# A change to a kernel

A Trainium2 kernel in raw Bass. Each change is traced through the code before it is run; then its result is given, and at the end why.

## The inputs

From the reference program:

~~~python
D_MODEL = 1024
BATCH = 1
SEQ = 512
DEPTH = 2
GRID_W = 64
CTX_LEN = 256
HEAD_DIM = 64
ROPE_BASE = 10000.0
EPS = 1e-6
NEG_INF = -1e30
ATTN_SCALE = HEAD_DIM ** -0.5
Q_BLOCK = 128
CHUNK = 128
A_GROUPS = 4
A_GROUP_DIM = 128
A_WIDTH = A_GROUPS * A_GROUP_DIM
B_HEADS = 4
B_QK_WIDTH = 2 * B_HEADS * HEAD_DIM
B_V_DIM = 2 * HEAD_DIM
B_V_WIDTH = B_HEADS * B_V_DIM
KV_START = 2 * A_WIDTH + B_QK_WIDTH
EVEN_IN = 2 * A_WIDTH + 2 * B_QK_WIDTH + B_V_WIDTH
EVEN_OUT = A_WIDTH + B_V_WIDTH
C_HEADS = 16
C_KV_HEADS = 4
C_GROUP = C_HEADS // C_KV_HEADS
WINDOW = 128
C_Q_WIDTH = C_HEADS * HEAD_DIM
C_KV_WIDTH = C_KV_HEADS * HEAD_DIM
C_IN = C_Q_WIDTH + 2 * C_KV_WIDTH
FFN_HIDDEN = ((8 * D_MODEL + 3 * 256 - 1) // (3 * 256)) * 256
N_EVEN = (DEPTH + 1) // 2
N_ODD = DEPTH // 2
ALPHA = (2 * DEPTH) ** 0.25
BETA = (8 * DEPTH) ** -0.25
LN_EPS = 1e-6
D_FF = ((math.ceil(8 * D_MODEL / 3) + 255) // 256) * 256
RWKV_HEAD = 64
D_A = 3 * D_MODEL // 4
H_A = D_A // RWKV_HEAD
def setup_inputs(seed=0):
    out = dict(first_inputs(seed))
    for name, value in second_inputs(seed + 1).items():
        if name != "x":
            out[name + "_2"] = value
    return out
def setup_inputs(seed=0):
    import zlib
    import numpy as np
    out = dict(_drawn_inputs(seed))
    spreads = {}
    factors = {'norm1_g': 8.0,
     'norm2_g': 6.718,
     'sgu_b': 3.604,
     'diff_lq1': 200.0,
     'diff_lk1': 4.423,
     'diff_lq2': 4.447,
     'diff_subln_g': 8.0,
     'odd_sink': 8.0,
     'final_g': 2.812,
     'ctx_2': 14.806,
     'ada_b_2': 5.44,
     'ev_w2_2': 8.0,
     'ev_a0_2': 8.0,
     'ev_a2_2': 6.339,
     'ev_k_k_2': 170.932,
     'ev_k_a_2': 6.936,
     'ev_r_k_2': 3.054,
     'ev_lnx_g_2': 200.0,
     'ev_lnx_b_2': 200.0,
     'ev_pool_scale_2': 37.187,
     'od_rpb_2': 64.0}
    for name, (base, spread) in spreads.items():
        noise = np.random.default_rng([zlib.crc32(name.encode()), seed]).standard_normal(out[name].shape)
        drawn = base * np.exp(spread * noise) if base else spread * noise
        out[name] = __import__('jax').numpy.asarray(drawn.astype(out[name].dtype))
    for name, factor in factors.items():
        out[name] = (out[name] * factor).astype(out[name].dtype)
    return out
~~~

## The kernel

This version passes the check below. Parts that the changes do not touch are left out, as marked.

~~~python
import math
from contextlib import ExitStack
import concourse.bass as bass
from concourse import mybir
F32 = mybir.dt.float32
F32R = mybir.dt.float32r
ALU = mybir.AluOpType
ACT = mybir.ActivationFunctionType
AX = mybir.AxisListType
P = 128
D = 1024
KC = D // P
# ... lines 13 to 18 left out
HALF = FC // 2
# ... lines 20 to 25 left out
ALPHA = 4 ** 0.25
# ... lines 27 to 62 left out
    def sem(self, name):
        s = self.k.nc.alloc_semaphore(f"{self.name}_{self.k.stage_no}_{name}", num=self.ids.pop(0))
        self.mine.append(s)
        return s
# ... lines 67 to 91 left out
        before = self.base[stage][slot] + sum(1 for e in pattern[:j] if e[0] == slot)
        return slot, before, sum(1 for e in pattern if e[0] == slot)
# ... lines 94 to 124 left out
        slot, before, per = self.count(self.at, j)
# ... lines 126 to 130 left out
        slot, before, per = self.count(self.at, j)
        eng.wait_ge(self.used[slot], per * i + before + 1)
class Split:
    def __init__(self, k, st, slots, width=KC * P):
        self.k, self.slots = k, slots
        self.high = st.sb("high", [P, slots, width], F32R)
        self.low = st.sb("low", [P, slots, width], F32R)
# ... lines 138 to 142 left out
    def write_high(self, act, i, j, base=0):
        feed = self.k.feed
        slot, before, per = feed.count(feed.at, j)
# ... lines 146 to 148 left out
        act.activation(self.high[:, j % self.slots, 0:w], feed.ring[:, slot, 0:w], ACT.Copy).then_inc(self.high_ready, 1)
    def write_low(self, pool, i, j, base=0):
        feed = self.k.feed
        slot, before, per = feed.count(feed.at, j)
        w = feed.plan[feed.at][2][j][1].shape[2]
        pool.wait_ge(self.high_ready, self.entry(i, j, base) + 1)
        pool.tensor_tensor(self.low[:, j % self.slots, 0:w], feed.ring[:, slot, 0:w],
                           self.high[:, j % self.slots, 0:w].bitcast(F32), ALU.subtract).then_inc(feed.used[slot], 1)
    def wait(self, pe, i, j):
        feed = self.k.feed
        slot, before, per = feed.count(feed.at, j)
# ... lines 160 to 168 left out
class VectorProducts:
# ... lines 170 to 173 left out
    def scalar(self, act):
        act.wait_ge(self.zeroed, 1)
        for s, name in enumerate(self.names):
            ins = act.activation(self.vec[:, :, s], col(self.k, name, 0, KC), ACT.Silu)
        ins.then_inc(self.vec_ready, 1)
# ... lines 179 to 202 left out
class SideModulation:
    def __init__(self, k, st, names, groups=6 * D // 512, bank=6, at=0):
# ... lines 205 to 220 left out
    def copy_by_scalar(self, act, group):
# ... lines 222 to 224 left out
        act.activation(self.rows[:, :], self.acc, ACT.Copy).then_inc(self.rows_copied, 1)
# ... lines 226 to 241 left out
def program(nc, io, out):
# ... lines 243 to 246 left out
    with ExitStack() as ctx:
# ... lines 248 to 256 left out
        k.ps = ctx.enter_context(nc.psum_tensor("ps", [P, 8, 512], F32))
# ... lines 258 to 336 left out
class channel_mixer(mixer):
    def __init__(self, k, tokens):
        self.k, self.tokens = k, tokens
    def __enter__(self):
        k = self.k
        self.stack = ExitStack()
        whole, crossed = [P, KC, self.tokens], [P, 3, 4, self.tokens // 2]
# ... lines 344 to 348 left out
        k.hn, k.cross = (highs[0], lows[0]), (highs[1], lows[1])
# ... lines 350 to 363 left out
def weight_plan(io):
# ... lines 365 to 368 left out
    def ffn(g, u, d):
        pairs = d[:, :, 0:(HALF - 1) * P].rearrange("(h q n) p (c w) -> h c q p n w", h=2, q=2, w=2 * P)
        singles = d.rearrange("(h n) p (c w) -> h c p n w", h=2, w=P)
        def down(m):
            if m >= 2 * (PHASES - 1):
                return singles[m - 2 * (PHASES - 1), HALF - 1]
            half, chunks = divmod(m // 2, HALF // 2)
# ... lines 376 to 428 left out
        norm = rms_stream(k, st, TOK, "mixer", 0, bank=5, r=3)
# ... lines 430 to 494 left out
def place_bias(k, sp, c):
    left = GRID_W - 16
    padded = k.padded.rearrange("(h r) c -> h r c", h=16)
    for half in range(2):
        for r in range(8):
            dst = k.bias_table[:, half, r, c, :, :]
            sp.dma_start(dst, padded[:, 7 - r:15 - r, left + 7 - 8 * half - c:left + 39 - 8 * half - c]).then_inc(k.bias_sem, 16)
# ... lines 502 to 505 left out
class StreamSums:
    def __init__(self, k, st, tokens, bank, updated, base, squares=None, per=1):
        self.per = per
        self.k, self.tokens, self.bank, self.updated, self.base, self.sq = k, tokens, bank, updated, base, squares
        self.squared, self.summed = st.sem("stream_squared"), st.sem("stream_summed")
    def scalar(self, act, c):
        act.wait_ge(self.updated, self.base + self.per * (c + 1))
        if c >= len(self.sq):
            act.wait_ge(self.summed, c - len(self.sq) + 1)
        act.activation(self.sq[c % len(self.sq)], self.k.h[:, c, 0:self.tokens], ACT.Square).then_inc(self.squared, 1)
# ... lines 516 to 523 left out
class TokenSums:
# ... lines 525 to 528 left out
        self.high, self.low = st.sb("factor_high", [P, self.q], F32R), st.sb("factor_low", [P, self.q], F32R)
    def build(self, act):
        act.activation(self.pick[:, :, :], self.k.ones[:, :].unsqueeze(1).to_broadcast([P, 4, P]), ACT.Copy, scale=0.0)
        act.drain()
        for i in range(4):
            rows = slice(32 * i, 32 * i + 32)
            ins = act.activation(self.pick[rows, i, :], self.k.ones[rows, :], ACT.Copy, scale=1.0 / 32)
        ins.then_inc(self.picks_ready, 1)
# ... lines 537 to 556 left out
class NormedStream:
    crosses = False
    def __init__(self, k, st, tokens, scale_at, shift_at, gain, offset=None, kept=False, context=False, by_columns=False,
                 squares=None, root_stays=False, rooted=False, bank=6, r=2, vectors=None):
        self.rooted = rooted
        self.k, self.tokens, self.normed = k, tokens, LAT if context else tokens
# ... lines 563 to 567 left out
        self.sq = st.sb("norm_sq", [P, 4, tokens if self.crosses else TOK]) if squares is None else squares
# ... lines 569 to 576 left out
        self.high_ready, self.low_ready, self.low_pool = st.sem("norm_stream_high"), st.sem("norm_stream_low"), st.sem("norm_low_pool")
        self.by_pool = () if by_columns else (2, 4, 6)
# ... lines 579 to 590 left out
    def wait(self, pe, c):
        if c in self.by_pool:
            pe.wait_ge(self.low_pool, self.by_pool.index(c) + 1)
        else:
            pe.wait_ge(self.low_ready, c + 1 - sum(1 for e in self.by_pool if e < c))
    def after_split(self, pool):
        pool.wait_ge(self.split_ready, 1)
    def gpsimd(self, pool, only=None):
        k, n = self.k, self.tokens
        for c in self.by_pool if only is None else (only,):
            pool.wait_ge(self.high_ready, c + 1)
            pool.tensor_tensor(k.hn[1][:, c, 0:n], self.sq[:, c % 4, 0:n], k.hn[0][:, c, 0:n].bitcast(F32),
                               ALU.subtract).then_inc(self.low_pool, 1)
    def tensor(self, pe):
        n = self.normed
        if self.offset is not None:
            pe.wait_ge(self.mean_split, 1)
            self.sums.spread(pe, self.root).then_inc(self.mean_spread, 1)
            for c in range(KC):
                pe.wait_ge(self.squared, c + 1)
                self.sums.add(pe, self.bank, self.sq[:, c % 4, 0:n], c == 0, c == KC - 1).then_inc(self.summed, 1)
        pe.wait_ge(self.split_ready, 1)
        self.sums.spread(pe, self.root).then_inc(self.spread, 1)
    def squares(self, act):
        n = self.normed
        for c in range(KC):
# ... lines 617 to 619 left out
            act.activation(self.sq[:, c % 4, 0:n], self.k.h[:, c, 0:n], ACT.Square).then_inc(self.squared, 1)
# ... lines 621 to 630 left out
    def high(self, act, chunks=range(KC)):
        k = self.k
        for c in chunks:
# ... lines 634 to 636 left out
            for a, b, s in spans(self.tokens):
# ... lines 638 to 643 left out
                for to, part in pieces:
                    ins = act.activation(to, part, ACT.Identity, bias=self.shifts[:, c, s:s + 1])
            if self.by_columns or c in self.by_pool:
                act.drain()
                slot = 2 + c % 2 if self.by_columns else c % 4
                ins = act.activation(k.hn[0][:, c, 0:self.tokens], self.sq[:, slot, 0:self.tokens], ACT.Copy)
            ins.then_inc(self.high_ready, 1)
    def slot(self, c):
        return c % 2 if self.by_columns else c % 4
    def low(self, dve, c):
        k = self.k
        dve.wait_ge(self.high_ready, c + 1)
        if self.by_columns:
            n = self.tokens
            dve.tensor_tensor(k.hn[1][:, c, 0:n], self.sq[:, 2 + c % 2, 0:n], k.hn[0][:, c, 0:n].bitcast(F32),
                              ALU.subtract).then_inc(self.low_ready, 1)
            return
        for a, b, s in spans(self.tokens):
            ins = dve.scalar_tensor_tensor(out=k.hn[1][:, c, a:b], in0=self.sq[:, c % 4, a:b], scalar=self.shifts[:, c, s:s + 1],
                                           in1=k.hn[0][:, c, a:b].bitcast(F32), op0=ALU.add, op1=ALU.subtract)
        ins.then_inc(self.low_ready, 1)
    def scale(self, dve, c):
        if c - 4 in self.by_pool:
            dve.wait_ge(self.low_pool, self.by_pool.index(c - 4) + 1)
        elif c >= 4 and self.by_pool:
            dve.drain()
        for a, b, s in spans(self.tokens):
            dst, src, gain = self.sq[:, self.slot(c), a:b], self.k.h[:, c, a:b], self.gains[:, c, s:s + 1]
            if b > self.normed:
                ins = dve.tensor_scalar(dst, src, gain, None, ALU.mult)
            else:
                ins = dve.scalar_tensor_tensor(out=dst, in0=src, scalar=gain, in1=self.root[:, a:b], op0=ALU.mult, op1=ALU.mult)
        ins.then_inc(self.scaled, 1)
# ... lines 677 to 737 left out
    def keep(self, dve):
# ... lines 739 to 743 left out
        if self.context:
            ins = dve.tensor_scalar(k.h[:, :, n:TOK], k.h[:, :, n:TOK], ALPHA, None, ALU.mult)
        for c in range(KC if self.offset is not None else 0):
            ins = dve.tensor_scalar(k.h[:, c, 0:n], k.h[:, c, 0:n], self.keeps[:, 1, c:c + 1], None, ALU.add)
        ins.then_inc(self.keep_done, 1)
        dve.drain()
def rms_stream(k, st, tokens, which, layer, kind=NormedStream, **more):
    scale_at, shift_at, gain = (1, 0, "norm1") if which == "mixer" else (4, 3, "norm2")
    return kind(k, st, tokens, scale_at, shift_at, col(k, gain, layer * KC, KC), **more)
def layer_stream(k, st, tokens, which, n, kind=NormedStream, **more):
# ... lines 754 to 758 left out
        for low in range(2):
# ... lines 760 to 781 left out
def layer_norm(k, tokens, which, bank):
    with ExitStack() as k.tmp, Stage(k, "layernorm") as st:
        sums = TokenSums(k, st, tokens)
        sq = st.sb("sq", [P, 4, TOK])
# ... lines 786 to 794 left out
        def _(pe):
            pe.wait_ge(mean_split, 1)
            sums.spread(pe, mean).then_inc(mean_spread, 1)
            for c in range(KC):
                pe.wait_ge(squared, c + 1)
                sums.add(pe, 1, sq[:, c % 4, 0:tokens], c == 0, c == KC - 1).then_inc(summed, 1)
# ... lines 801 to 803 left out
        def _(act):
            sums.build(act)
            for c in range(KC):
# ... lines 807 to 809 left out
                act.activation(sq[:, c % 4, 0:tokens], k.h[:, c, 0:tokens], ACT.Square).then_inc(squared, 1)
# ... lines 811 to 830 left out
def tile_products(k, pe, i, j, dst, src, tokens, split=None, chunks=range(KC), first=True, last=True, between=None):
# ... lines 832 to 874 left out
def project_out(k, tokens, gate_at, squares, restore=False):
    with ExitStack() as k.tmp, Stage(k, "project") as st:
# ... lines 877 to 880 left out
        sq = st.sb("sq", [P, 2, tokens]) if squares else None
# ... lines 882 to 894 left out
        def _(act):
            split.write_high(act, 0, 0)
            for c in range(KC):
                act.activation(mixed[0][:, c, :], k.mo[:, c, 0:tokens], ACT.Copy).then_inc(high_ready, 1)
# ... lines 899 to 907 left out
        def _(pe):
# ... lines 909 to 916 left out
            for c in range(KC):
# ... lines 918 to 921 left out
                if c:
                    first_tile(c - 1, split.low, mixed[0])
            first_tile(KC - 1, split.low, mixed[0])
# ... lines 925 to 936 left out
        def _(dve):
            split.write_low(dve, 0, 0)
            for c in range(KC):
                dve.wait_ge(high_ready, c + 1)
                dve.tensor_tensor(mixed[1][:, c, :], k.mo[:, c, 0:tokens], mixed[0][:, c, :].bitcast(F32),
                                  ALU.subtract).then_inc(low_ready, 1)
# ... lines 943 to 949 left out
def residual(k, dve, tokens, gate_at, n, r):
    for a, b, s in spans(tokens):
        hs = k.h[:, bass.ds(n, 1), a:b].rearrange("p a t -> p (a t)")
        ins = dve.scalar_tensor_tensor(out=hs, in0=region(k, r)[:, a:b], scalar=k.mod[:, bass.ds(n + gate_at * KC, 1), s],
                                       in1=hs, op0=ALU.mult, op1=ALU.add)
    return ins
# ... lines 956 to 990 left out
PLAIN = 2
PHASES = FC // 2
def pair_chunk(n):
    paired = HALF - 1
    half, chunk = divmod(n, paired) if n < 2 * paired else (n - 2 * paired, paired)
    return HALF * half + chunk
def operand_order():
    order = [(name, n) for n in range(PLAIN) for name in ("a11", "a12", "a21", "a22")]
    order += [("a11", PLAIN), ("a12", PLAIN)]
    for n in range(PLAIN, FC):
# ... lines 1001 to 1003 left out
        order += [("a22", n), ("s4", n)]
        order += [("down", 2 * (n - PLAIN)), ("down", 2 * (n - PLAIN) + 1)]
# ... lines 1006 to 1012 left out
OPERAND_AT = {name: e for e, name in enumerate(OPERANDS)}
PRODUCTS = [(name, n) for name, n in OPERANDS if name != "down" and n >= PLAIN]
PRODUCT_AT = {name: p for p, name in enumerate(PRODUCTS)}
TAKEN_AT = {name: e for e, name in enumerate(name for name in PRODUCTS if name[0] != "a11")}
FEED_TILES = list(dict.fromkeys(operand_tile(name, n) for name, n in OPERANDS))
FEED_AT = {tile: j for j, tile in enumerate(FEED_TILES)}
class CrossedStream(NormedStream):
    crosses = True
    def __init__(self, k, st, tokens, *more, fourth=None, scratch=None, **named):
# ... lines 1022 to 1027 stand in the diff
    def second_half(self):
        return [(max(a, self.half), b, s) for a, b, s in spans(self.tokens)]
    def values(self, name, c):
        h, n = self.half, self.tokens
        if name in ("t1", "t2", "t3"):
            j = int(name[1]) - 1
            return tuple(x[:, j, c, :] for x in self.k.cross)
        row, cols = {"b11": (c, slice(0, h)), "t4": (c, slice(h, n)), "b21": (c + 4, slice(0, h)), "b22": (c + 4, slice(h, n))}[name]
        return tuple(x[:, row, cols] for x in self.k.hn)
    def prepare(self, dve):
        super().prepare(dve)
        dve.drain()
        dve.tensor_tensor(self.step_shifts[:, :, :], self.shifts[:, 4:8, :], self.shifts[:, 0:4, :], ALU.subtract)
        dve.tensor_tensor(self.context_shifts[:, :], self.shifts[:, 0:4, 1], self.shifts[:, 0:4, 0], ALU.subtract)
# ... lines 1042 to 1048 stand in the diff
        dve.drain()
        for a, b, s in self.second_half():
            if s:
                dve.scalar_tensor_tensor(out=t1[:, a - h:b - h], in0=upper[:, a:b], scalar=self.context_shifts[:, c:c + 1],
                                         in1=upper[:, a - h:b - h], op0=ALU.add, op1=ALU.subtract)
            else:
                dve.tensor_tensor(t1[:, a - h:b - h], upper[:, a:b], upper[:, a - h:b - h], ALU.subtract)
        for a, b, s in self.second_half():
            step, op = (self.shifts[:, c, s:s + 1], ALU.subtract) if shifted else (self.step_shifts[:, c, s:s + 1], ALU.add)
# ... lines 1058 to 1082 stand in the diff
        high, low = (x[:, 0:4, self.half:self.tokens] for x in self.k.hn)
        pool.tensor_tensor(low, self.fourth[:, :, :], high.bitcast(F32), ALU.subtract).then_inc(self.fourth_low, 1)
    def keep_scale(self, dve, c):
        k, n = self.k, self.normed
        dve.scalar_tensor_tensor(out=k.h[:, c, 0:n], in0=k.h[:, c, 0:n], scalar=self.keeps[:, 0, c:c + 1],
                                 in1=self.root, op0=ALU.mult, op1=ALU.mult).then_inc(self.keep_scaled, 1)
    def keep_shift(self, act, c):
        k, n = self.k, self.normed
        act.wait_ge(self.keep_scaled, c + 1)
        act.activation(k.h[:, c, 0:n], k.h[:, c, 0:n], ACT.Identity, bias=self.keeps[:, 1, c:c + 1]).then_inc(self.keep_shifted, 1)
class Operands:
    SLOTS = 6
    def __init__(self, k, st):
        self.k = k
        self.high, self.low = (st.sb(name, [P, self.SLOTS, 512], F32R) for name in ("high", "low"))
# ... lines 1098 to 1100 left out
    def raw(self, name, n):
# ... lines 1102 to 1105 left out
        else:
            second = name in ("a12", "a22")
        return self.k.ring[:, slot, 512 * second:512 * second + 512]
    def source(self, name, n):
        return self.sums[:, int(name[1]) - 1, :] if name[0] == "s" else self.raw(name, n)
    def wait_raw(self, eng, name, n):
        slot, before, _ = self.k.feed.count(self.k.feed.at, FEED_AT[operand_tile(name, n)])
        eng.wait_ge(self.k.feed.landed[slot], 16 * (before + 1))
    def write_high(self, act, e):
# ... lines 1115 to 1119 left out
        if name[0] == "s":
            act.wait_ge(self.sums_ready, 4 * (n - PLAIN) + int(name[1]))
        else:
            self.wait_raw(act, name, n)
        act.activation(self.high[:, e % self.SLOTS, :], self.source(name, n), ACT.Copy).then_inc(self.high_ready, 1)
    def write_low(self, pool, e):
# ... lines 1126 to 1128 left out
        pool.tensor_tensor(self.low[:, slot, :], self.source(name, n), self.high[:, slot, :].bitcast(F32), ALU.subtract).then_inc(self.low_ready, 1)
# ... lines 1130 to 1132 left out
        else:
            last = name == "a22" or name == "a12" and n < PLAIN or name == "s4" and n == PLAIN
# ... lines 1135 to 1138 left out
    def add_first_two(self, dve, n):
        self.wait_raw(dve, "a11", n)
        self.wait_raw(dve, "a22", n)
        if n > PLAIN:
            dve.wait_ge(self.low_ready, OPERAND_AT["s3", n - 1] + 1)
        dve.tensor_tensor(self.sums[:, 0, :], self.raw("a21", n), self.raw("a22", n), ALU.add).then_inc(self.sums_ready, 1)
        dve.drain()
        dve.tensor_tensor(self.sums[:, 1, :], self.sums[:, 0, :], self.raw("a11", n), ALU.subtract).then_inc(self.sums_ready, 1)
    def add_last_two(self, dve, n):
        dve.tensor_tensor(self.sums[:, 2, :], self.raw("a11", n), self.raw("a21", n), ALU.subtract).then_inc(self.sums_ready, 1)
        if n > PLAIN:
            dve.wait_ge(self.low_ready, OPERAND_AT["s4", n - 1] + 1)
        dve.drain()
        dve.tensor_tensor(self.sums[:, 3, :], self.raw("a12", n), self.sums[:, 1, :], ALU.subtract).then_inc(self.sums_ready, 1)
# ... lines 1153 to 1159 left out
    def wait_product(self, eng, name, n):
        eng.wait_ge(self.products, OPERAND_AT[name, n] + 1)
def feed_forward(k, tokens, gate_at, squares, stream, next_c=None, next_bias=None):
    feed, side = k.feed, k.side
    H = tokens // 2
    UNITS = 2 if tokens == TOK else 1
    PER = KC * UNITS
    with ExitStack() as k.tmp, Stage(k, "feed") as st:
        operands, table = Operands(k, st), st.sb("table", [P, 1])
# ... lines 1169 to 1172 left out
        with ExitStack() as front:
            rest = k.tmp
            with ExitStack() as k.tmp:
                fourth = st.sb("norm_fourth", [P, 4, H])
            k.tmp = front
            norm = stream(st, vectors=vectors, fourth=fourth, scratch=upper[:, :])
# ... lines 1179 to 1192 left out
        def hidden(n, low):
            return hid[:, (n + 1) % 3, low, :]
# ... lines 1195 to 1200 left out
        def later_banks(n):
            return (6,) if norm.kept and n == PLAIN else (4, 5, 6)
# ... lines 1203 to 1254 left out
        def _(pe):
# ... lines 1256 to 1259 left out
            def opening():
# ... lines 1261 to 1269 left out
                for b, names in ((0, ("a11", "a12")), (2, ("a21", "a22"))):
                    for part, name in enumerate(names):
                        slot = OPERAND_AT[name, 0] % operands.SLOTS
                        for j in range(4):
                            c = 4 * part + j
                            norm.wait(pe, c)
                            for half in range(2):
                                mm = pe.matmul(k.ps[:, b + half, 0:H], operands.high[:, slot, P * j:P * j + P],
                                               k.hn[1][:, c, H * half:H * half + H], start=False, stop=c == KC - 1)
                        mm.then_inc(operands.products, 1)
                side_pair(1)
            def plain(n):
                for b, names in ((0, ("a11", "a12")), (2, ("a21", "a22"))):
                    pe.wait_ge(multiplied if b else gated, n)
                    for part, name in enumerate(names):
                        slot = operands.wait(pe, OPERAND_AT[name, n])
                        for j in range(4):
                            c, cols = 4 * part + j, slice(P * j, P * j + P)
                            high, low = operands.high[:, slot, cols], operands.low[:, slot, cols]
                            for half in range(2):
                                dst, at = k.ps[:, b + half, 0:H], slice(H * half, H * half + H)
                                pe.matmul(dst, high, k.hn[0][:, c, at], start=c == 0, stop=False)
                                pe.matmul(dst, high, k.hn[1][:, c, at], start=False, stop=False)
                                mm = pe.matmul(dst, low, k.hn[0][:, c, at], start=False, stop=c == KC - 1)
                        mm.then_inc(operands.products, 1)
                    side_pair(2 * n + b // 2)
            def product(name, n, values):
                p = PRODUCT_AT[name, n]
                if p < 4:
                    pe.wait_ge(gated if p < 2 else multiplied, PLAIN)
                else:
                    before, m = PRODUCTS[p - 4]
                    if name in ("s2", "s1") and n > PLAIN:
                        pe.wait_ge(y_free, PER // 2 * (n - 1 - PLAIN) + last_unit(n - 1, 0 if name == "s2" else 1) + 1)
                    elif before == "a11":
                        pe.wait_ge(s1_ready, m - PLAIN + 1)
# ... lines 1306 to 1309 left out
                for c in range(4):
                    cols = slice(c * P, (c + 1) * P)
                    high, low = operands.high[:, slot, cols], operands.low[:, slot, cols]
# ... lines 1313 to 1315 left out
                    mm = pe.matmul(dst, low, vh, start=False, stop=c == 3)
                mm.then_inc(operands.products, 1)
            def unit_products(phase, u, chunks):
                t, a, b = unit_columns(u)
                dst = unit_bank(phase, u, b - a)
                for i in chunks:
                    entry, at = down_operand(phase, t, i)
                    slot = operands.wait(pe, OPERAND_AT["down", entry])
                    high, low = operands.high[:, slot, at:at + P], operands.low[:, slot, at:at + P]
# ... lines 1325 to 1327 left out
                    mm = pe.matmul(dst, low, values[0], start=False, stop=i == 1)
# ... lines 1329 to 1332 left out
            def down(phase, units):
# ... lines 1334 to 1337 left out
                else:
                    n = PLAIN + 2 * phase + (1 if units[0] else 0)
                    if n < FC - 1:
                        pe.wait_ge(s1_ready, n - PLAIN + 2)
                    wait_taken(pe, *(("a12", n + 1) if n < FC - 1 else ("s3", n)))
                    if n > PLAIN:
                        pe.wait_ge(y_free, PER // 2 * (n - PLAIN))
# ... lines 1345 to 1365 left out
            for n in range(1, PLAIN):
                plain(n)
            product("a11", PLAIN, "b11")
            product("a12", PLAIN, "b21")
            pe.wait_ge(norm.cross_low, 4)
            for n in range(PLAIN, FC):
                product("s2", n, "t2")
                product("s1", n, "t1")
                product("s3", n, "t3")
# ... lines 1375 to 1378 left out
                if n == PLAIN:
                    pe.wait_ge(norm.fourth_low, 1)
                product("a22", n, "t4")
                product("s4", n, "b22")
                if n == (PLAIN + 1 if norm.kept else PLAIN):
# ... lines 1384 to 1389 left out
        def _(act):
            def following(name, n):
                operands.write_high(act, OPERAND_AT[name, n] + operands.SLOTS)
            def plain_gate(n):
                operands.wait_product(act, "a12", n)
                act.activation(halves(gate(n)), k.ps[:, 0:2, 0:H], ACT.Silu).then_inc(gated, 1)
            def first_copy(n):
                operands.wait_product(act, "a11", n)
                if n > PLAIN:
                    wait_taken(act, "s2", n - 1)
                act.activation(s1[:, :], bank("a11", n), ACT.Copy).then_inc(s1_ready, 1)
                following("a11", n)
                following("a12", n)
# ... lines 1403 to 1409 stand in the diff
                    operands.wait_product(act, "down", 4 * ((n - 3) // 2) + 3)
                act.activation(hidden(n, 0), gate(n), ACT.Copy).then_inc(hid_high_ready, 1)
            def keep_some(n, part):
                if norm.kept and n < PLAIN + 2:
                    norm.keep_shift(act, 4 * (n - PLAIN) + part)
            def side_tiles(m):
                for tile in range(2 * m, 2 * m + 2) if next_c else ():
                    side.issue(act, side.at, 0, only=tile)
            operands.write_high(act, 0)
            operands.write_high(act, 1)
# ... lines 1420 to 1425 left out
            side_tiles(1)
            following("a11", 0)
            plain_gate(0)
            following("a12", 0)
            following("a21", 0)
            norm.high_cross(act, 0)
            following("a22", 0)
            side_tiles(2)
            norm.high_cross(act, 1)
            following("a11", 1)
            following("a12", 1)
            side_tiles(3)
# ... lines 1438 to 1450 stand in the diff
                following("s1", n)
                keep_some(n, 0)
                following("s3", n)
                keep_some(n, 1)
                if n < FC - 1:
                    first_copy(n + 1)
                    side_tiles(3 + n)
                keep_some(n, 2)
                following("a22", n)
                following("s4", n)
# ... lines 1461 to 1463 left out
                for j in range(2):
                    following("down", 2 * (n - PLAIN) + j)
            put_hidden(FC - 1)
# ... lines 1467 to 1471 left out
        def _(dve):
            def lower_left(n):
                operands.wait_product(dve, "a12", n)
                dve.wait_ge(s1_ready, n - PLAIN + 1)
                dve.tensor_tensor(gate(n)[:, 0:H], s1[:, :], bank("a12", n), ALU.add).then_inc(taken, 1)
            def plain_multiply(n):
                operands.wait_product(dve, "a22", n)
                dve.wait_ge(gated, n + 1)
                g = halves(gate(n))
                dve.tensor_tensor(g, g, k.ps[:, 2:4, 0:H], ALU.mult).then_inc(multiplied, 1)
            def residual_unit(phase, u):
# ... lines 1483 to 1487 left out
                for lo, hi, s in spans(tokens):
                    lo, hi = max(a, lo), min(b, hi)
                    if lo < hi:
                        hs = k.h[:, t, lo:hi]
                        ins = dve.scalar_tensor_tensor(out=hs, in0=src[:, lo - a:hi - a], scalar=k.mod[:, t + gate_at * KC, s:s + 1],
                                                       in1=hs, op0=ALU.mult, op1=ALU.add)
                ins.then_inc(y_free, 1)
# ... lines 1495 to 1497 left out
            def put_low(n):
                dve.wait_ge(hid_high_ready, n + 1)
                dve.tensor_tensor(hidden(n, 1), gate(n), hidden(n, 0).bitcast(F32), ALU.subtract).then_inc(hid_low_ready, 1)
            def keep_some(n, part):
                if norm.kept and n < PLAIN + 2:
                    norm.keep_scale(dve, 4 * (n - PLAIN) + part)
                    if n == PLAIN + 1 and part == 3:
                        dve.drain()
                        dve.sem_inc(norm.root_free, 1)
            if next_c:
                sm.products.clear(dve)
            norm.vector(dve)
            norm.cross(dve, 0)
            plain_multiply(0)
            norm.cross(dve, 1)
            if next_c:
                sm.take(dve, 0)
            norm.cross(dve, 2)
# ... lines 1516 to 1527 stand in the diff
                operands.wait_product(dve, "s2", n)
                dve.tensor_tensor(u2[:, :], s1[:, :], bank("s2", n), ALU.add).then_inc(taken, 1)
                dve.drain()
                keep_some(n, 0)
                operands.wait_product(dve, "s1", n)
                dve.tensor_tensor(gate(n)[:, second], u2[:, :], bank("s1", n), ALU.add).then_inc(taken, 1)
                dve.drain()
                keep_some(n, 1)
                operands.wait_product(dve, "s3", n)
# ... lines 1537 to 1542 left out
                operands.wait_product(dve, "a22", n)
                dve.tensor_tensor(upper[:, first], upper[:, first], bank("a22", n), ALU.add).then_inc(taken, 1)
# ... lines 1545 to 1561 left out
            put_low(FC - 1)
# ... lines 1563 to 1573 left out
def project_in(k, name, work, slots, q_tokens, rope=False, more=None, stream=None):
# ... lines 1575 to 1582 left out
    with ExitStack() as k.tmp, Stage(k, name) as st:
        split = Split(k, st, slots)
        norm = stream(st) if stream else None
# ... lines 1586 to 1658 left out
        def _(act):
# ... lines 1660 to 1670 left out
            for n, (kind, tiles, first) in enumerate(work):
                last = entries[n] + len(tiles) - 1
                if kind == "v":
                    if norm and norm.kept and not groups:
                        act.wait_ge(norm.keep_done, 1)
                    for t in range(T):
# ... lines 1677 to 1681 left out
                        act.activation(k.v[:, t, P * first:P * (first + len(tiles))], k.ps[:, bank, 0:P * len(tiles)],
                                       ACT.Copy).then_inc(values_copied, 1)
                    groups += 1
                    refill(n)
                else:
# ... lines 1687 to 1692 left out
                    act.activation(dst[:, 0:tokens], src, ACT.Copy, scale=scale).then_inc(feature_copied, 1)
# ... lines 1694 to 1713 left out
class PairAttention:
# ... lines 1715 to 1741 left out
        before = 2 if self.narrow else 1
# ... lines 1743 to 1785 left out
    def prepare(self, dve, n, s, parts, bound=HUGE):
# ... lines 1787 to 1789 left out
        for m, (a, b, added) in enumerate(parts):
            last = m == len(parts) - 1
            least = self.negmax[:, n % 2, s:s + 1] if last else self.least[:, n % 2, s:s + 1]
            ins = dve.tensor_tensor_reduce(self.scores[:, s, self.lead + a:self.lead + b], self.score_area(n, s)[:, a:b], added,
                                           -1.0, bound, ALU.add, ALU.min, least)
            if last:
                ins.then_inc(self.max_ready, 1)
# ... lines 1797 to 1810 left out
    def scalar(self, act):
# ... lines 1812 to 1819 left out
        def copy(n, s):
# ... lines 1821 to 1824 left out
            act.activation(self.turned[:, n % 2, s, 0:P * len(steps[n]["blocks"])], area, ACT.Copy).then_inc(self.turned_ready, 1)
# ... lines 1826 to 1840 left out
def gating_mlp(k):
    nc, feed = k.nc, k.feed
    T, G = TOK // P, 4
    with Stage(k, "gating") as st:
        split = Split(k, st, 5)
        norm = rms_stream(k, st, TOK, "mixer", 0, rooted=True, r=3, squares=k.mo[:, 0:4, :])
# ... lines 1847 to 1929 left out
        def _(dve):
            norm.vector(dve)
            for t in range(T):
# ... lines 1933 to 1936 left out
                for g in range(G):
                    ins = dve.bn_aggr(mv[:, t, g, :], stats[:, t, g, :])
            ins.then_inc(var_ready, 1)
# ... lines 1940 to 1942 left out
            for g in range(G):
                for t in range(T):
                    part = v[:, t, g * P:(g + 1) * P]
                    ins = dve.tensor_scalar(part, part, mv[:, t, g, 0:1], rstd[:, t, g:g + 1], ALU.subtract, ALU.mult)
                ins.then_inc(normed, 1)
# ... lines 1948 to 1958 left out
def diff_attention(k):
    H, T = 4, TOK // P
    N = H * T
    FIRST = 2 * KC
    with Stage(k, "diff") as st:
# ... lines 1964 to 2007 left out
        def _(pe):
            def scores(n):
# ... lines 2010 to 2014 left out
                for at, (a, b) in enumerate(u["keys"]):
                    for s in range(2):
                        half = slice(64 * s, 64 * s + 64)
# ... lines 2018 to 2061 left out
        def _(act):
# ... lines 2063 to 2070 left out
            def copy(n):
# ... lines 2072 to 2074 left out
                act.activation(turned[:, n % 2, 0:units[n]["n"]], region(k, 2, units[n]["n"]), ACT.Copy).then_inc(turned_ready, 1)
# ... lines 2076 to 2088 left out
            for h in range(H):
                act.wait_ge(head_turned, h + 1)
                act.activation(k.mo[:, 4 + h, :], region(k, h % 2), ACT.Copy, scale=gain[:, :]).then_inc(head_read, 1)
# ... lines 2092 to 2234 left out
        for half in range(2):
# ... lines 2236 to 2239 left out
def neighbourhood_attention(k):
    LEFT = {0: [(128, 256), (64, 128)], 1: [(128, 384)], 2: [(256, 512)], 3: [(384, 512), (0, 64)]}
    AT, WIDTH = (256, 0, 0, 448), (192, 256, 256, 192)
    with Stage(k, "neighbour") as st:
# ... lines 2244 to 2274 left out
        def _(pool):
            def mask_bias(pair, s):
# ... lines 2277 to 2279 left out
                raw = raw_bias[:, s, :].rearrange("p (r j c) -> p j r c", r=8, j=4)
# ... lines 2281 to 2327 left out
def shift_mix(dve, dst, raw, own, before, after):
    for op in range(3):
        for a, n, off in ((0, LAT, 1), (LAT, CTX, LAT + 2)):
            d = dst[:, a:a + n]
            if op == 0:
                ins = dve.tensor_scalar(d, raw[:, off:off + n], own, None, ALU.mult)
            else:
                o = off - 1 if op == 1 else off + 1
                ins = dve.scalar_tensor_tensor(out=d, in0=raw[:, o:o + n], scalar=before if op == 1 else after, in1=d,
# ... lines 2337 to 2340 left out
RAWW = TOK + 3
# ... lines 2342 to 2344 left out
def lora_and_pooling(k):
    feed = k.feed
    wide_high, wide_low, _ = k.lora
    with Stage(k, "lora") as st:
# ... lines 2349 to 2357 left out
        raw = lora_raw(k)
# ... lines 2359 to 2376 left out
        def _(pool):
# ... lines 2378 to 2382 left out
            pool.memset(raw[:, :, :], 0.0).then_inc(zeroed, 1)
# ... lines 2384 to 2404 left out
        def _(act):
# ... lines 2406 to 2410 left out
            for at, j in enumerate(LORA_ORDER):
                if at == 4:
                    act.wait_ge(mixed, 2)
                    act.activation(wd, wd, ACT.Tanh)
                    act.activation(wide_high[:, 1, :], ad, ACT.Copy).then_inc(high_ready, 1)
                    act.drain()
                    act.activation(wide_high[:, 0, :], wd, ACT.Copy).then_inc(high_ready, 1)
# ... lines 2418 to 2423 left out
                for a, n, off in (((0, LAT, 1), (LAT, CTX, LAT + 2)) if j < 3 else seqs):
                    dst = raw[:, j, off:off + n] if j < 3 else pads[0][:, j - 3, off:off + n]
                    ins = act.activation(dst, region(k, at % 4)[:, a:a + n], ACT.Copy)
                ins.then_inc(copied, 1)
        @st.block.vector
        def _(dve):
# ... lines 2430 to 2453 left out
            for a, n, off in seqs:
                ins = dve.tensor_tensor(pooled[:, :, a:a + n], pooled[:, :, a:a + n], pads[0][:, :, off:off + n], ALU.subtract)
            ins.then_inc(pooled_ready, 1)
            for j, dst in enumerate((wd, ad)):
                dve.wait_ge(copied, j + 3)
                shift_mix(dve, dst, raw[:, j, :], own[:, j:j + 1], mu(0, j), mu(1, j)).then_inc(mixed, 1)
# ... lines 2460 to 2463 left out
QT = TOK // 4
# ... lines 2465 to 2494 left out
def rwkv_in(k):
# ... lines 2496 to 2498 left out
    with Stage(k, "rwkv_in") as st:
        split = Split(k, st, 4)
        sums = HeadSums(k, st)
        raw = st.sb("raw", [P, 3, RAWW])
        mix, unit = st.sb("mix", [P, 2, 3, TOK]), st.sb("unit", [P, 2, TOK])
        sq, root = st.sb("sq", [P, TOK]), st.sb("root", [P, QT])
# ... lines 2505 to 2530 left out
        def _(pool):
            st.clear_last(pool)
            sums.clear(pool)
            for e in range(1, 3 * PAIRS):
                split.write_low(pool, 0, e)
                if e == 1:
                    for at in (0, LAT + 1, TOK + 2):
                        ins = pool.memset(raw[:, :, at:at + 1], 0.0)
                    ins.then_inc(padded, 1)
        @st.block.tensor
        def _(pe):
# ... lines 2542 to 2544 left out
            def add_squares(i):
# ... lines 2546 to 2550 left out
                sums.quarters(pe, 6, sq).then_inc(summed, 1)
# ... lines 2552 to 2569 left out
        def _(act):
# ... lines 2571 to 2579 left out
            for i in range(PAIRS):
                for m in range(3):
# ... lines 2582 to 2590 left out
                    act.activation(raw[:, m, LAT + 2:TOK + 2], region(k, t % 3)[:, LAT:TOK], ACT.Copy).then_inc(copied, 1)
# ... lines 2592 to 2642 left out
def rwkv_pairs(k):
# ... lines 2644 to 2646 left out
    GR = NCH // 2
# ... lines 2648 to 2652 left out
    with Stage(k, "rwkv") as st:
# ... lines 2654 to 2680 left out
        t1, root = st.sb("t1", [P, TOK]), st.sb("root", [P, QT])
        S = {n: st.sem(n) for n in (
            "constants", "par_landed", "own_ready", "wa_landed", "landed", "val_even", "val_odd", "prep_done",
            "decay_done", "decay_ready", "decay_free", "a_done", "a_ready", "lin_ready", "cum_ready", "exp_ready", "op_done",
            "v_turned", "v_copied", "l_done", "lt_ready", "turn_done", "turn_copied",
            "ct_ready", "xd_first", "g_done", "g_copied", "u_done", "x_ready", "join_even", "join_odd",
            "state_ready", "z_done", "z_copied", "sa_done", "sa_copied", "ds_done", "y_done",
# ... lines 2688 to 2734 left out
        def _(pool):
            st.clear_last(pool)
            sums.clear(pool)
            def low_weights(j):
                pool.wait_ge(S["wa_high_ready"], j + 1)
                pool.tensor_tensor(wa_low[:, j % 2, :], wa[:, :], wa_high[:, j % 2, :].bitcast(F32), ALU.subtract).then_inc(S["wa_split"], 1)
# ... lines 2741 to 2756 left out
            def add_bonus(e):
                pool.wait_ge(S["affine_done"], e + 1)
                pool.wait_ge(S["bonus_ready"], e + 1)
                pool.tensor_tensor(k.mo[:, e, :], k.mo[:, e, :], t1[:, :], ALU.add).then_inc(S["added"], 1)
# ... lines 2761 to 2780 left out
            def recur(i):
                j = i + 1
                if j < PAIRS:
                    for c in range(2):
# ... lines 2785 to 2790 left out
                        pool.tensor_tensor(xd[:, d, gs, :], ident2[:, :].unsqueeze(1).to_broadcast([P, GR, RC]), ct[:, d, gs, :],
                                           ALU.subtract).then_inc(S["xd_first"], 1)
# ... lines 2793 to 2805 left out
        def _(pe):
# ... lines 2807 to 2862 left out
            def variance(e):
                pe.wait_ge(S["y_copied"], e + 1)
                sums.quarters(pe, 4, t1).then_inc(S["var_done"], 1)
# ... lines 2866 to 3032 left out
        def _(act):
            def split_weights(j):
# ... lines 3035 to 3037 left out
                act.activation(wa_high[:, j % 2, :], wa[:, :], ACT.Copy).then_inc(S["wa_high_ready"], 1)
            def half_bias(j, n):
                return halves_of[:, j, n:n + 1]
            def tanh_decay(j, d):
# ... lines 3042 to 3047 left out
                act.activation(decay, decay, ACT.Copy, scale=0.5, bias=0.5).then_inc(S["decay_ready"], 1)
# ... lines 3049 to 3064 left out
            def copy_g(i, l, c):
# ... lines 3066 to 3069 left out
                act.activation(flat(g[:, d, gs, :]), k.ps[:, c, 0:GR * 32], ACT.Copy).then_inc(S["g_copied"], 1)
            def copy_join(i, c):
# ... lines 3072 to 3074 left out
                act.activation(flat(g[:, d, gs, :]), k.ps[:, c, 0:GR * 32], ACT.Copy).then_inc(S["g_copied"], 1)
            def join(i, c):
                d, gs = COMBOS[c]
                act.wait_ge(S["u_done"], 20 * i + 16 + c + 1)
                for h in range(2):
                    qs = QUADS[2 * h + d]
                    ins = act.activation(xd[qs, d, gs, 32 - 32 * d:64 - 32 * d], k.ps[qs, c, GR * 32:GR * 64].rearrange("p (n c) -> p n c", c=32),
                                         ACT.Copy, scale=-1.0)
                ins.then_inc(S["join_odd"], 1)
            def square_y(e):
                act.wait_ge(S["y_done"], e + 1)
                act.activation(t1[:, :], R2, ACT.Square)
                act.activation(k.mo[:, e, :], R2, ACT.Copy).then_inc(S["y_copied"], 1)
# ... lines 3088 to 3140 left out
            def copy_values(j, part):
                act.wait_ge(S["v_turned"], 2 * j + part + 1)
                lo, hi = ((0, 8), (8, 12))[part]
                act.activation(flat(vt[:, j % 2, lo:hi, :]), k.ps[:, 7, 0:(hi - lo) * RC], ACT.Copy).then_inc(S["v_copied"], 1)
            def copy_turned(j, w):
                u, d = divmod(w, 2)
                act.wait_ge(S["turn_done"], 12 * j + w + 1)
                act.activation(turned[:, d, 2 * u:2 * u + 2, :, :].rearrange("p n b c -> p (n b c)"), k.ps[:, 7, 0:4 * RC],
                               ACT.Copy).then_inc(S["turn_copied"], 1)
            def recur(i):
                j = i + 1
                for s in range(NCH):
                    if i >= 0:
                        for d in range(2):
                            act.wait_ge(S["z_done"], 24 * i + (2 * s + d + 1))
                            act.activation(zs[:, d, :], k.ps[:, d, 0:64], ACT.Copy).then_inc(S["z_copied"], 1)
# ... lines 3157 to 3176 left out
        def _(dve):
# ... lines 3178 to 3231 left out
            def join(i, c):
                d, gs = COMBOS[c]
                dve.wait_ge(S["u_done"], 20 * i + 16 + c + 1)
                for h in range(2):
                    qs = QUADS[2 * h + d]
                    ins = dve.tensor_scalar(xd[qs, d, gs, 32 - 32 * d:64 - 32 * d], k.ps[qs, c, GR * 32:GR * 64].rearrange("p (n c) -> p n c", c=32),
# ... lines 3238 to 3451 left out
~~~

## The check

Each version is built for the chip and then run in the instruction-level simulator with its race detector on. The run must end, and the outputs must be finite and agree with the reference within bounds. A version can fail by a data race, a semaphore race, a deadlock, NaN or inf, wrong values, a read of memory that it has not written, or a refusal by the build. The simulator fills memory that was never written with NaN and refuses most reads of bytes that still belong to an earlier tile.

## Change 1, to the kernel above

~~~diff
--- before.py
+++ after.py
@@ -1022,6 +1022,7 @@
         super().__init__(k, st, tokens, *more, **named)
         self.half, self.fourth, self.scratch = tokens // 2, fourth, scratch
         self.crossed, self.cross_high, self.cross_low = st.sem("norm_crossed"), st.sem("norm_cross_high"), st.sem("norm_cross_low")
+        self.fourth_raw = st.sem("norm_fourth_raw")
         self.fourth_high, self.fourth_low = st.sem("norm_fourth_high"), st.sem("norm_fourth_low")
         self.root_free = st.sem("norm_root_free")
         self.keep_scaled, self.keep_shifted = st.sem("norm_keep_scaled"), st.sem("norm_keep_shifted")
@@ -1042,7 +1043,7 @@
     def cross(self, dve, c):
         h, upper, lower = self.half, self.scratch, self.sq[:, c, :]
         shifted = c + 4 in self.by_pool
-        t1, t2, t3 = (self.k.cross_raw[:, j, c, :] for j in range(3))
+        t1, t2, t3 = self.k.cross_raw[:, 0, c, :], lower[:, h:self.tokens], self.k.cross_raw[:, 2, c, :]
         for a, b, s in spans(self.tokens):
             dve.scalar_tensor_tensor(out=upper[:, a:b], in0=self.k.h[:, c, a:b], scalar=self.gains[:, c, s:s + 1],
                                      in1=self.root[:, a:b], op0=ALU.mult, op1=ALU.mult)
@@ -1058,25 +1059,33 @@
             dve.scalar_tensor_tensor(out=t3[:, a - h:b - h], in0=lower[:, a:b], scalar=step, in1=upper[:, a:b], op0=op, op1=ALU.subtract)
         dve.drain()
         if shifted:
-            dve.tensor_tensor(t2, lower[:, h:self.tokens], t1, ALU.subtract)
-            dve.drain()
-            dve.tensor_tensor(self.fourth[:, c, :], lower[:, 0:h], t2, ALU.subtract).then_inc(self.crossed, 1)
+            dve.wait_ge(self.low_pool, self.by_pool.index(c + 4) + 1)
+            dve.tensor_tensor(t2, t2, t1, ALU.subtract).then_inc(self.crossed, 1)
         else:
             for a, b, s in self.second_half():
-                dve.scalar_tensor_tensor(out=t2[:, a - h:b - h], in0=lower[:, a:b], scalar=self.shifts[:, c + 4, s:s + 1],
-                                         in1=t1[:, a - h:b - h], op0=ALU.add, op1=ALU.subtract)
-            dve.drain()
-            dve.scalar_tensor_tensor(out=self.fourth[:, c, :], in0=lower[:, 0:h], scalar=self.shifts[:, c + 4, 0:1],
-                                     in1=t2, op0=ALU.add, op1=ALU.subtract).then_inc(self.crossed, 1)
-        dve.drain()
+                ins = dve.scalar_tensor_tensor(out=t2[:, a - h:b - h], in0=t2[:, a - h:b - h], scalar=self.shifts[:, c + 4, s:s + 1],
+                                               in1=t1[:, a - h:b - h], op0=ALU.add, op1=ALU.subtract)
+            ins.then_inc(self.crossed, 1)
+    def add_fourth(self, dve, c):
+        h, lower, t2 = self.half, self.sq[:, c, :], self.sq[:, c, self.half:self.tokens]
+        if c + 4 in self.by_pool:
+            ins = dve.tensor_tensor(self.fourth[:, c, :], lower[:, 0:h], t2, ALU.subtract)
+        else:
+            ins = dve.scalar_tensor_tensor(out=self.fourth[:, c, :], in0=lower[:, 0:h], scalar=self.shifts[:, c + 4, 0:1],
+                                           in1=t2, op0=ALU.add, op1=ALU.subtract)
+        ins.then_inc(self.fourth_raw, 1)
     def high_cross(self, act, c):
         act.wait_ge(self.crossed, c + 1)
-        act.activation(self.k.cross[0][:, :, c, :], self.k.cross_raw[:, :, c, :], ACT.Copy).then_inc(self.cross_high, 1)
+        high, raw = self.k.cross[0], self.k.cross_raw
+        act.activation(high[:, 0:3:2, c, :], raw[:, 0:3:2, c, :], ACT.Copy)
+        act.activation(high[:, 1, c, :], self.sq[:, c, self.half:self.tokens], ACT.Copy).then_inc(self.cross_high, 1)
     def low_cross(self, pool, c):
         pool.wait_ge(self.cross_high, c + 1)
         high, low = (x[:, :, c, :] for x in self.k.cross)
-        pool.tensor_tensor(low, self.k.cross_raw[:, :, c, :], high.bitcast(F32), ALU.subtract).then_inc(self.cross_low, 1)
+        pool.tensor_tensor(low[:, 0:3:2, :], self.k.cross_raw[:, 0:3:2, c, :], high[:, 0:3:2, :].bitcast(F32), ALU.subtract)
+        pool.tensor_tensor(low[:, 1, :], self.sq[:, c, self.half:self.tokens], high[:, 1, :].bitcast(F32), ALU.subtract).then_inc(self.cross_low, 1)
     def high_fourth(self, act):
+        act.wait_ge(self.fourth_raw, 4)
         act.activation(self.k.hn[0][:, 0:4, self.half:self.tokens], self.fourth[:, :, :], ACT.Copy).then_inc(self.fourth_high, 1)
     def low_fourth(self, pool):
         pool.wait_ge(self.fourth_high, 1)
@@ -1403,7 +1412,7 @@
             def put_hidden(n):
                 act.wait_ge(multiplied, n + 1)
                 if n == 0:
-                    act.wait_ge(norm.crossed, 4)
+                    act.wait_ge(norm.fourth_raw, 4)
                 if n == 2:
                     act.wait_ge(norm.fourth_low, 1)
                 if n >= 3:
@@ -1438,13 +1447,12 @@
             plain_gate(1)
             norm.high_cross(act, 2)
             norm.high_cross(act, 3)
-            put_hidden(0)
             following("a21", 1)
             following("a22", 1)
-            operands.wait_product(act, "a22", 1)
+            first_copy(PLAIN)
+            side_tiles(4)
             norm.high_fourth(act)
-            side_tiles(4)
-            first_copy(PLAIN)
+            put_hidden(0)
             for n in range(PLAIN, FC):
                 following("s2", n)
                 put_hidden(n - 1)
@@ -1516,12 +1524,14 @@
             norm.cross(dve, 3)
             if not norm.kept:
                 dve.sem_inc(norm.root_free, 1)
-            put_low(0)
             plain_multiply(1)
             dve.drain()
             lower_left(PLAIN)
+            for c in range(4):
+                norm.add_fourth(dve, c)
             if next_c:
                 sm.take(dve, 1)
+            put_low(0)
             first, second = slice(0, H), slice(H, tokens)
             for n in range(PLAIN, FC):
                 put_low(n - 1)
~~~

### Trace

1. Hunks in order.
 - `__init__`: one new semaphore, `norm_fourth_raw`.
 - `cross`: t2 moves from `cross_raw[:, 1, c, :]` to `self.sq[:, c, half:tokens]`, in place. The write of `fourth` leaves `cross`, as does the closing drain. A wait on `low_pool` is added for c = 0 and 2.
 - `add_fourth`: a new VectorE step, sq[c] to `fourth[:, c, :]`, incrementing `fourth_raw`.
 - `high_cross` and `low_cross`: each becomes two instructions. Parts 0 and 2 come from `cross_raw`, part 1 from sq.
 - `high_fourth`: waits `fourth_raw` 4.
 - `put_hidden(0)`: waits `fourth_raw` 4 instead of `crossed` 4.
 - ScalarE queue: `first_copy(PLAIN)` and `side_tiles(4)` go first, then `high_fourth`, then `put_hidden(0)`. The wait on product ("a22", 1) is gone.
 - VectorE queue: `put_low(0)` moves behind `lower_left(PLAIN)` and four `add_fourth`.

2. Arithmetic. Previously t2 = lower[h:] (+shift) − t1 and fourth = lower[0:h] (+shift) − t2. The in-place t2 uses the same operands, and `add_fourth` repeats the second formula with the same two branches. For c = 1 and 3, `second_half()` covers h to tokens piece by piece, and each piece reads only its own columns. The values agree.

3. Is overwriting sq[c][h:] safe against readers of normalized chunk c+4? With `by_pool` (2, 4, 6), chunk 4 is in sq[0] and chunk 6 in sq[2], both read on GpSimd by `gpsimd`. The new waits are `low_pool` ≥ 2 for c = 0 and ≥ 3 for c = 2, reached by the increments for chunks 4 and 6. Chunks 5 and 7 are read by VectorE's own `low`, and two drains in `cross` lie before the overwrite. Closed.

4. Operand rules. `high[:, 0:3:2, c, :]` and `raw[:, 0:3:2, c, :]` step only in free dimensions and select parts 0 and 2. GpSimd touches SBUF only. All sources have a writer: t1 and t3 in `cross_raw`, t2 in sq. Closed.

5. Semaphore counts. `crossed` rises once per c in both branches, the second through the last `ins`. `cross_high` and `cross_low` rise once per c, on the later instruction of each pair. `fourth_raw` reaches 4. The two instructions of a pair are on one queue; PE waits for `cross_low` 4, and the increment sits on the later GpSimd instruction. Closed.

6. Removed wait on ("a22", 1). `high_fourth` writes `hn[0][:, 0:4, half:]`, which `plain(1)` reads. `first_copy(PLAIN)` now precedes it and waits for product ("a11", 2), issued by PE after `plain(1)`. The Trainium skill's page on TensorE states that matmuls complete in program order. Closed.

7. Deadlock. VectorE `lower_left(2)` needs `s1_ready` 1 and product ("a12", 2). ScalarE `first_copy(2)` needs product ("a11", 2) and comes before the wait on `fourth_raw`. PE issues both products before its wait on `cross_low` 4. `add_fourth` then gives `fourth_raw` 4, ScalarE runs `high_fourth` and `put_hidden(0)`, and VectorE's `put_low(0)` waits `hid_high_ready` 1. No cycle in the printed lines.

8. Where do `fourth` and `hid` lie? `fourth` is allocated in an inner `with ExitStack() as k.tmp`, which closes at once, before `norm` is built in `front`. So its bytes are free again when norm's buffers are placed. The allocation of `hid` is left out. `hidden(n)` uses slot (n+1) % 3: n = 2 uses slot 0 and waits for `fourth_low`, and n = 0 uses slot 1 and formerly waited for `crossed` 4, the end of VectorE's use of sq. With slots of 2·tokens floats and `fourth` of 4·tokens/2 floats, slot 0 is exactly the size of `fourth`. This fits one base address: `fourth` over sq[0] and sq[1], slot 1 over sq[2] and sq[3]. The old order fits too, since fourth[1] fell on sq[0][h:] only after `cross(0)`.

9. Under that layout, who still reads sq late? Formerly `high_cross` and `low_cross` did not read sq, so `crossed` was the end of sq. Now GpSimd's `low_cross(c)` reads sq[c][h:], and its completion is `cross_low`. The only printed wait on `cross_low` is PE's, ahead of `product("s2", 2, ...)`.
 - VectorE `add_fourth(1)` writes fourth[1] over sq[0][h:], the t2 that `low_cross(0)` reads. Before it come waits on product ("a12", 2) and `s1_ready`.
 - ScalarE `put_hidden(0)` writes hid slot 1, high part, over sq[2], which `low_cross(2)` reads. Its waits are `multiplied` 1 and `fourth_raw` 4.
 - VectorE `put_low(0)` writes the low part over sq[3], which `low_cross(3)` reads.
 None of these waits names `cross_low`.

10. Can another chain supply the order? Products ("a11", 2) and ("a12", 2) need operand entries 8 and 9, whose high parts are issued by `following("a21", 0)` and `following("a22", 0)`, before `high_cross(1)`. A GpSimd queue mirroring that order writes those low parts before `low_cross(1)`, so the products do not cover c = 2 and 3. The GpSimd body is left out, so this cannot be settled. No printed line closes it.

11. Same-engine overlap in `add_fourth`. Under the layout of step 8, `add_fourth(1)` writes sq[0][h:] right after `add_fourth(0)` reads it, with no drain. `scale` puts `dve.drain()` before rewriting a slot that `low` has just read, so the kernel treats such a reuse as needing a drain. The Trainium skill's page on VectorE describes a start-to-start gap that is not a data-visibility fence, and it does not state a rule for write after read. This stays a second possible race.

12. `gate(0)`. Formerly `put_low(0)` preceded `lower_left(2)`, which writes gate(2)[:, 0:H]. Now `put_hidden(0)` reads gate(0) after it, because `fourth_raw` 4 follows `lower_left(2)` on VectorE. If `gate` has two buffers, gate(0) is overwritten and its first half gives wrong hidden values. With three it is safe. Its definition is left out. The printed loop needs only two, so this is a further risk.

13. RAW into `add_fourth`: the drain after `plain_multiply(1)` separates it from t2 of `cross(3)`. Closed.

14. Weighing. Arithmetic, counts and deadlock close. The riskiest accesses are GpSimd's new reads of sq in `low_cross` against `put_hidden(0)`, `put_low(0)` and `add_fourth(1)`, ordered by no printed wait and only perhaps by an unseen GpSimd order. The missing drain adds to that, and the reuse of gate(0) would give wrong values afterwards. The forecast is a failure, first as a data race on the reused sq bytes, with real doubt since allocations and the GpSimd queue are left out.

Verdict before the run: it fails with a data race (chance of passing: 36 in 100).

### Result

The version failed with a data race.

~~~text
RaceCondition: Single-core race (core 0)
WRITE(feed_7_hid) without proper synchronization with prior op READ(feed_7_norm_sq) which is Pool instruction #59, but this WRITE is only synchronized with Pool instructions through #57.
Prior Instruction I-4233 :  PL TensorTensor out=[dt.float32r@cross_low6_set+1920:[[4608, 128], [1, 384]]] in=[dt.float32@feed_7_norm_sq_set+1152:[[3072, 128], [1, 384]], dt.float32@cross_high6_set+1920:[[4608, 128], [1, 384]]] op=AluOpType.subtract  update:S[feed_7_norm_cross_low]++1
Current Instruction I-9695 : DVE TensorTensor wait:S[feed_7_hid_high_ready]>=1 out=[dt.float32r@feed_7_hid_set+2304:[[4608, 128], [1, 768]]] in=[dt.float32@feed_7_gate_set:[[1536, 128], [1, 768]], dt.float32@feed_7_hid_set+1536:[[4608, 128], [1, 768]]] op=AluOpType.subtract  update:S[feed_7_hid_low_ready]++1
~~~

## Trying a fix

Step 9 found it: `put_low(0)` writes hid+2304; Pool #59, `low_cross(1)`, reads norm_sq+1152; VectorE knows Pool through #57. Waiting before `add_fourth` also protects, through `fourth_raw`, `put_hidden(0)`. Gate row 1536 holds two buffers of 768, likely confirming step 12: `lower_left(PLAIN)` must follow.

~~~diff
--- before.py
+++ after.py
@@ -1527,10 +1527,12 @@
             plain_multiply(1)
             dve.drain()
-            lower_left(PLAIN)
+            dve.wait_ge(norm.cross_low, 4)
             for c in range(4):
                 norm.add_fourth(dve, c)
+            put_low(0)
+            dve.drain()
+            lower_left(PLAIN)
             if next_c:
                 sm.take(dve, 1)
-            put_low(0)
             first, second = slice(0, H), slice(H, tokens)
             for n in range(PLAIN, FC):
~~~

`cross_low` 4 orders all GpSimd reads before the reuse of sq. `put_low(0)` waits for ScalarE's read of gate(0), so `lower_left(PLAIN)` overwrites it afterwards. ScalarE's `first_copy(PLAIN)` needs product a11, not `lower_left`, and PE waits for `cross_low` 4 before s2, so no printed cycle appears. The unseen GpSimd queue and the undrained overlap inside the four `add_fourth` steps remain risks; a pass is more likely than not. Chance of passing: 76 in 100.

The patched version passed the check.

The run confirms that the patched version passes the check; it was not run on a chip. The patch cures the race. The wait before `add_fourth` holds those four steps back too, perhaps more than needed: whether it protects `fourth` rests on left-out allocations. It gives up `lower_left(PLAIN)` ahead of `put_low(0)`. The gate reorder and its drain rest on a guess about `gate`, and no run tested them alone.

## Why change 1 failed

Before the change, `low_cross` did not read sq, so `act.wait_ge(norm.crossed, 4)` was enough to free sq for `hid`. `fourth_raw` does not take its place, because it follows VectorE's steps and not GpSimd's last reads in `low_cross`.

The rule is the Trainium skill's overview: engines run in parallel, and unsynchronised access to the same memory is a real hazard. A chip is exposed to the race as well.

For `gate`, which likely has two buffers, the old order read gate(0) before `lower_left(PLAIN)` wrote it.

The trace in hindsight. The forecast was right. Step 9 decided it: GpSimd's new sq reads against `put_low(0)`, with no wait on `cross_low`.

Step 8 is false: "`fourth` over sq[0] and sq[1], slot 1 over sq[2] and sq[3]". The message puts slot 1's low part over bytes of sq[1][h:], so sq starts more than 768 and less than 1920 elements after `hid`. Step 9 is false in "over sq[3], which `low_cross(3)` reads": the reported pair is sq[1] and `low_cross(1)`. Its "over sq[2], which `low_cross(2)` reads" is false as well: with those offsets the high part of slot 1 ends before sq[2] begins, and the low part ends before sq[3] begins. Its `add_fourth(1)` over sq[0][h:] rests on the same false layout.

Step 10 rested on the left-out GpSimd body; the message settles that no chain covers #59. Step 11's overlap was a guess; the patched version keeps those `add_fourth` calls undrained between them. Step 12's two-buffer doubt is supported by the gate row of 1536; the patched version removes it.

To carry over. When a change moves an intermediate into a buffer whose bytes a later tensor reuses, list every engine that now reads the buffer and check that the later writer is ordered after each one's last read, by its own wait, by an explicit drain where the reader is its own engine, or through a chain of others. When a copy is postponed, check that its source buffer is not rewritten first.
